# A change to a kernel

A Trainium2 kernel in Tile. Each change is traced through the code before it is run; then its result is given, and at the end why.

## The inputs

From the reference program:

~~~python
D_MODEL = 2048
BATCH = 1
SEQ = 256
DEPTH = 1
ATTN_WIDTH = D_MODEL // 2
ATTN_HEAD_DIM = 128
ATTN_HEADS = ATTN_WIDTH // ATTN_HEAD_DIM
DILATED_BRANCHES = ((128, 1), (512, 4), (2048, 16))
ROPE_THETA = 500000.0
ROPE_DIM = ATTN_HEAD_DIM // 4
HG_WIDTH = D_MODEL - ATTN_WIDTH
HG_EXPAND = 128
HG_HEADS = HG_WIDTH // HG_EXPAND
HG_CHUNK = 64
MIX_WIDTH = ATTN_WIDTH + HG_WIDTH
IN_COLS = 3 * ATTN_WIDTH + 4 * HG_WIDTH
D_FF = 4 * D_MODEL
N_MOD = 6
EPS = 1e-6
N_MIXERS = 3
SB_HEADS = 16
SB_HEAD_DIM = D_MODEL // SB_HEADS
SB_WIDTH = SB_HEADS * SB_HEAD_DIM
Q_BLOCK = 128
GM_CHUNK = 128
GM_GROUPS = 16
GM_WIDTH = D_MODEL
GM_GROUP_DIM = GM_WIDTH // GM_GROUPS
SSD_INNER = 2 * D_MODEL
SSD_HEAD_DIM = 64
SSD_HEADS = SSD_INNER // SSD_HEAD_DIM
SSD_GROUPS = 8
SSD_HPG = SSD_HEADS // SSD_GROUPS
SSD_STATE = 128
SSD_CONV = 4
SSD_CHUNK = 128
SSD_CONV_DIM = SSD_INNER + 2 * SSD_GROUPS * SSD_STATE
SSD_PROJ = SSD_INNER + SSD_CONV_DIM + SSD_HEADS
def setup_inputs(seed=0):
    out = dict(first_inputs(seed))
    for name, value in second_inputs(seed + 1).items():
        if name != "x":
            out[name + "_2"] = value
    return out
def setup_inputs(seed=0):
    import zlib
    import numpy as np
    out = dict(_drawn_inputs(seed))
    spreads = {}
    factors = {'norm1_w': 4.108,
     'q_norm_w': 8.0,
     'k_norm_w': 8.0,
     'attn_out_norm_w': 4.353,
     'hg_lb_logits': 6.899,
     'hg_norm_w': 6.569,
     'norm_mix_g_2': 4.396,
     'norm_mlp_g_2': 3.654,
     'sb_q_norm_g_2': 8.0,
     'sb_k_norm_g_2': 8.0}
    for name, (base, spread) in spreads.items():
        noise = np.random.default_rng([zlib.crc32(name.encode()), seed]).standard_normal(out[name].shape)
        drawn = base * np.exp(spread * noise) if base else spread * noise
        out[name] = __import__('jax').numpy.asarray(drawn.astype(out[name].dtype))
    for name, factor in factors.items():
        out[name] = (out[name] * factor).astype(out[name].dtype)
    return out
~~~

## The kernel

This version passes the check below.

~~~python
import math
from contextlib import ExitStack
import numpy as np
import concourse.bass as bass
import concourse.tile as tile
from concourse import mybir
from concourse._compat import with_exitstack
F32 = mybir.dt.float32
F32R = mybir.dt.float32r
I32 = mybir.dt.int32
U8 = mybir.dt.uint8
AF = mybir.ActivationFunctionType
ALU = mybir.AluOpType
AX = mybir.AxisListType
P = 128
T = 256
D = 2048
NK = D // P
DH = 128
EPS = 1e-6
NEG = -1.0e30
KC = 2
C_N1, C_N2, C_MIX, C_MLP, C_AO, C_LB = 0, 16, 32, 48, 64, 72
C_Q, C_K, C_HG, C_SQ, C_SK = 88, 89, 90, 91, 92
C_ALL = 93
PIECES = (25600.0, 134.0, 1.921875, 0.005126953125, 1.621246337890625e-05,
          4.190951585769653e-08, 8.822098607197404e-11, 9.325873406851315e-14)
TWO_PI = (6.28125, 0.0019350051879882812, 3.019813448190689e-07)
ROUND = 12582912.0
@with_exitstack
def kernel_body(ctx: ExitStack, tc: tile.TileContext, I: dict, out: bass.AP, dbg=None):
    nc = tc.nc
    V, S, G, TE = nc.vector, nc.scalar, nc.gpsimd, nc.tensor
    cp = ctx.enter_context(tc.tile_pool(name="cp", bufs=1))
    xp = ctx.enter_context(tc.tile_pool(name="xp", bufs=1))
    wp = ctx.enter_context(tc.tile_pool(name="wp", bufs=HL))
    tp = ctx.enter_context(tc.tile_pool(name="tp", bufs=WT))
    sp = ctx.enter_context(tc.tile_pool(name="sp", bufs=4))
    ap = ctx.enter_context(tc.tile_pool(name="ap", bufs=4))
    psA = ctx.enter_context(tc.tile_pool(name="psA", bufs=4, space=bass.MemoryType.PSUM))
    psB = ctx.enter_context(tc.tile_pool(name="psB", bufs=4, space=bass.MemoryType.PSUM))
    def big():
        return tp.tile([P, 1024], F32, tag="w", name="w")
    def bank():
        return psB.tile([P, 512], F32, tag="ps", name="ps")
    def small(n, dt=F32):
        return sp.tile([P, n], dt, tag=f"s{n}", name=f"s{n}")
    def const(name, shape, dt=F32, tag=None):
        t = cp.tile(shape, dt, tag=tag or "c_" + name, name="c_" + name)
        nc.sync.dma_start(out=t, in_=I["const_" + name])
        return t
    def tap(name, t):
        if dbg is not None and name in dbg:
            nc.sync.dma_start(out=dbg[name], in_=t)
    ident = cp.tile([P, P], F32, name="ident")
    crow = big()[0:NK, 0:P]
    nc.sync.dma_start(out=crow, in_=I["c"].rearrange("a (k p) -> (a k) p", p=P))
    nc.scalar.dma_start(out=ident, in_=I["const_ident"])
    ones = cp.tile([P, P], F32, name="ones")
    V.memset(ones, 1.0)
    def logexp(after=None):
        if after is None:
            S.preload_act_table_set("natural_log_exp_and_others")
        else:
            with tc.issue_after(after.ins):
                S.preload_act_table_set("natural_log_exp_and_others")
    logexp()
    csil = cp.tile([P, NK], F32, name="csil")
    ps = bank()
    TE.transpose(ps[:, :NK], crow, ident[:NK, :NK])
    ctmp = small(NK)
    S.activation(ctmp, ps[:, :NK], AF.Exp, scale=-1.0)
    V.tensor_scalar(ctmp, ctmp, 1.0, None, ALU.add)
    V.reciprocal(ctmp, ctmp)
    V.tensor_tensor(csil, ps[:, :NK], ctmp, ALU.mult)
    x = xp.tile([P, 2, D], F32, name="x")
    cols = cp.tile([P, C_ALL], F32, name="cols")
    bcols = cp.tile([P, 6 * NK], F32, name="bcols")
    def col(at, k):
        return cols[:, at + k : at + k + 1]
    def x_input():
        for t in range(2):
            nc.sync.dma_start(out=x[:, t, :], in_=I["x"][0, t * P : (t + 1) * P, :])
    rows = big()[:, 0 : 2 * P]
    def small_loads():
        yield nc.sync.dma_start(out=rows[0 : 6 * NK, P : 2 * P], in_=I["b_ada"].rearrange("a (k p) -> (a k) p", p=P))
        for at, n, src in (
            (C_N1, 16, I["norm1_w"]), (C_N2, 16, I["norm2_w"]), (C_MIX, 16, I["norm_mix_g_2"]),
            (C_MLP, 16, I["norm_mlp_g_2"]), (C_AO, 8, I["attn_out_norm_w"]),
            (C_LB, 16, I["hg_lb_logits"]), (C_Q, 1, I["q_norm_w"]), (C_K, 1, I["k_norm_w"]),
            (C_HG, 1, I["hg_norm_w"]), (C_SQ, 1, I["sb_q_norm_g_2"]), (C_SK, 1, I["sb_k_norm_g_2"]),
        ):
            yield nc.sync.dma_start(out=rows[at : at + n, 0:P], in_=src.rearrange("a (k p) -> (a k) p", p=P))
    def small_columns():
        ps = bank()
        TE.transpose(ps[:, :C_ALL], rows[:C_ALL, 0:P], ident[:C_ALL, :C_ALL])
        TE.transpose(ps[:, P : P + 6 * NK], rows[: 6 * NK, P : 2 * P], ident[: 6 * NK, : 6 * NK])
        V.tensor_copy(cols, ps[:, :C_ALL])
        V.tensor_copy(bcols, ps[:, P : P + 6 * NK])
    def ada_steps(sec, done, halves=(0, 1), bias=False):
        for h in halves:
            acc = ap.tile([P, 1024], F32, tag="ada", name="ada")
            c = sec * D + h * 1024
            if bias:
                G.memset(acc, 0.0)
                nc.scalar.dma_start(out=acc[0:1, :], in_=I["b_ada"][0:1, c : c + 1024])
            for k in range(NK):
                w = wp.tile([P, 1024], F32, tag="raw", name="raw", bufs=RAW)
                nc.sync.dma_start(out=w, in_=I["w_ada"][0, k * P : (k + 1) * P, c : c + 1024])
                if k or bias:
                    V.scalar_tensor_tensor(acc, w, csil[:, k : k + 1], acc, ALU.mult, ALU.add)
                else:
                    V.tensor_scalar(acc, w, csil[:, k : k + 1], None, ALU.mult)
                yield
            done(acc, h)
    def sum_cols(res, acc, sec, k0, n):
        pt = bank()
        for j in range(n):
            TE.matmul(pt[:, j : j + 1], acc[:, j * P : (j + 1) * P], ones[:, 0:1], start=True, stop=True)
        V.tensor_tensor(res[:, k0 : k0 + n], pt[:, 0:n], bcols[:, sec * NK + k0 : sec * NK + k0 + n], ALU.add)
    done2 = []
    def ada_cols(res, sec, half=None):
        def done(acc, h):
            sum_cols(res, acc, sec, 8 * h, 8)
            if half is not None:
                half.append(h)
        return done
    def ada_rows(acc, h):
        for p in range(2):
            c = slice(p * 512, (p + 1) * 512)
            ps = bank()
            TE.matmul(ps, ones, acc[:, c], start=True, stop=True)
            S.copy(acc[:, c], ps)
        gates.append(acc)
    def gate_cols(i, b):
        return gates[2 * i + b // 2][:, (b % 2) * 512 : (b % 2 + 1) * 512]
    gates = []
    mod_scale = cp.tile([P, NK], F32, name="mod_scale")
    mod_shift = cp.tile([P, NK], F32, name="mod_shift")
    mod_a = cp.tile([P, NK], F32, name="mod_a")
    def ada_gain(at, k0=0, k1=NK):
        V.scalar_tensor_tensor(mod_a[:, k0:k1], mod_scale[:, k0:k1], 1.0, cols[:, at + k0 : at + k1],
                               ALU.add, ALU.mult)
    def rsqrt(ss, n, scale):
        m = small(n)
        V.tensor_scalar(m, ss, scale, EPS, ALU.mult, ALU.add)
        y = small(n)
        S.activation(y, m, AF.Ln)
        S.activation(y, y, AF.Exp, scale=-0.5)
        u = small(n)
        V.tensor_tensor(u, y, y, ALU.mult)
        V.scalar_tensor_tensor(u, u, -0.5, m, ALU.mult, ALU.mult)
        V.scalar_tensor_tensor(y, u, 1.5, y, ALU.add, ALU.mult)
        return y
    ada_queue, side_queue = [], []
    rate = {"ada": 0.0, "side": 0.0}
    due = {"ada": 0.0, "side": 0.0}
    def step(queue):
        while queue:
            try:
                next(queue[0])
                return
            except StopIteration:
                queue.pop(0)
    def ada_tick():
        step(ada_queue)
    def tick():
        for name, queue in (("ada", ada_queue), ("side", side_queue)):
            due[name] += rate[name]
            while due[name] >= 1.0:
                due[name] -= 1.0
                step(queue)
    def drain(queue):
        while queue:
            step(queue)
    def chunk(w, r0, c0):
        raw = wp.tile([P, KC, 512], F32, tag="raw", name="raw", bufs=RAW)
        nc.sync.dma_start(
            out=raw, in_=w[r0 : r0 + KC * P, c0 : c0 + 512].rearrange("(j p) n -> p j n", p=P)
        )
        hi = wp.tile([P, KC, 512], F32R, tag="hi", name="hi")
        lo = wp.tile([P, KC, 512], F32R, tag="lo", name="lo")
        with tc.high_priority(offset=AHEAD):
            S.copy(hi, raw)
            V.tensor_tensor(lo, raw, hi.bitcast(F32), ALU.subtract)
        return hi, lo
    def banks2():
        return [psA.tile([P, 512], F32, tag="acc", name="acc") for _ in range(2)]
    def gemm(xh, xl, w, r0, c0, accs, kr=(0, NK), first=True, last=True):
        for k0 in range(kr[0], kr[1], KC):
            hi, lo = chunk(w, r0 + k0 * P, c0)
            for t in range(2):
                for j in range(KC):
                    k = k0 + j
                    a, b = xh[:, k, t * P : (t + 1) * P], xl[:, k, t * P : (t + 1) * P]
                    TE.matmul(accs[t], a, hi[:, j, :], start=first and k == kr[0], stop=False, skip_group_check=True)
                    TE.matmul(accs[t], a, lo[:, j, :], start=False, stop=False, skip_group_check=True)
                    TE.matmul(accs[t], b, hi[:, j, :], start=False, stop=last and k == kr[1] - 1, skip_group_check=True)
            tick()
    def gemm_t(xh, xl, w, r0, c0, accs, kr=(0, NK), first=True, last=True):
        for k0 in range(kr[0], kr[1], KC):
            hi, lo = chunk(w, r0 + k0 * P, c0)
            for m in range(4):
                o = accs[m // 2][:, (m % 2) * T : (m % 2 + 1) * T]
                for j in range(KC):
                    k = k0 + j
                    a, b = hi[:, j, m * P : (m + 1) * P], lo[:, j, m * P : (m + 1) * P]
                    TE.matmul(o, a, xh[:, k, :], start=first and k == kr[0] and m % 2 == 0, stop=False, skip_group_check=True)
                    TE.matmul(o, a, xl[:, k, :], start=False, stop=False, skip_group_check=True)
                    TE.matmul(o, b, xh[:, k, :], start=False, stop=last and k == kr[1] - 1, skip_group_check=True)
            tick()
    def transposes(dst, src):
        TE.transpose(dst, src, ident)
    def split_cols(ps, yh, yl, k, g):
        for j in range(2):
            p = ps[:, j * T : (j + 1) * T]
            S.activation(yh[:, k + j, :], p, AF.Copy, scale=col(g, k + j))
            V.scalar_tensor_tensor(
                yl[:, k + j, :], p, col(g, k + j), yh[:, k + j, :].bitcast(F32), ALU.mult, ALU.subtract
            )
    def block_transposed(b, src=None):
        if src is None:
            src = [x[:, t, b * 512 : (b + 1) * 512] for t in range(2)]
        for h in range(2):
            ps = bank()
            for j in range(2):
                k = 2 * h + j
                for t in range(2):
                    transposes(ps[:, j * T + t * P : j * T + (t + 1) * P], src[t][:, k * P : (k + 1) * P])
            yield 4 * b + 2 * h, ps
    def block_sumsq(b, ss):
        for t in range(2):
            j = big()
            S.activation(
                j[:, 0:512], x[:, t, b * 512 : (b + 1) * 512], AF.Square,
                accum_out=ss[:, t * 4 + b : t * 4 + b + 1],
            )
    def row_rsqrt(ss):
        s2 = small(2)
        V.tensor_reduce(s2, ss.rearrange("p (t b) -> p t b", t=2), AX.X, ALU.add)
        return rsqrt(s2, 2, 1.0 / D)
    def block_raw(b, src=None):
        t = big()
        for k, ps in block_transposed(b, src):
            S.copy(t[:, (k % 4) * T : (k % 4 + 2) * T], ps)
        return t
    def norm_full(ss):
        r = row_rsqrt(ss)
        d = big()[:, 0:T]
        ps = bank()
        for t in range(2):
            V.tensor_scalar(d[:, t * P : (t + 1) * P], ident, r[:, t : t + 1], None, ALU.mult)
            TE.matmul(ps[:, t * P : (t + 1) * P], ones, d[:, t * P : (t + 1) * P], start=True, stop=True)
        rb = cp.tile([P, T], F32, tag="rb", name="rb")
        S.copy(rb, ps[:, 0:T])
        return rb
    def norm_apply(raws, rb, yh, yl, ks=range(NK)):
        for k in ks:
            y = raws[k // 4][:, (k % 4) * T : (k % 4 + 1) * T]
            V.scalar_tensor_tensor(y, y, mod_a[:, k : k + 1], rb, ALU.mult, ALU.mult)
            S.activation(yh[:, k, :], y, AF.Identity, bias=mod_shift[:, k : k + 1])
            V.scalar_tensor_tensor(
                yl[:, k, :], y, mod_shift[:, k : k + 1], yh[:, k, :].bitcast(F32), ALU.add, ALU.subtract
            )
    def pair(name):
        return [xp.tile([P, NK, T], F32R, tag=f"{name}{i}", name=f"{name}{i}") for i in range(2)]
    def head_norm(accs, r=None):
        ss = small(8)
        for t in range(2):
            for h in range(4):
                S.activation(sp.tile([P, P], F32, tag="junk", name="junk", bufs=2), accs[t][:, h * DH : (h + 1) * DH], AF.Square,
                             scale=1.0 if r is None else r[:, t : t + 1], accum_out=ss[:, t * 4 + h : t * 4 + h + 1])
        rr = rsqrt(ss, 8, 1.0 / DH)
        if r is not None:
            V.tensor_tensor(rr.rearrange("p (t h) -> p t h", t=2), rr.rearrange("p (t h) -> p t h", t=2),
                            r.unsqueeze(2).to_broadcast([P, 2, 4]), ALU.mult)
        y = big()
        for t in range(2):
            for h in range(4):
                S.activation(y[:, t * 512 + h * DH : t * 512 + (h + 1) * DH], accs[t][:, h * DH : (h + 1) * DH],
                             AF.Copy, scale=rr[:, t * 4 + h : t * 4 + h + 1])
        return y
    def heads_transposed(y, g):
        r = big()
        for h in range(2):
            ps = bank()
            for j in range(2):
                for t in range(2):
                    k = 2 * h + j
                    transposes(ps[:, j * T + t * P : j * T + (t + 1) * P],
                               y[:, t * 512 + k * P : t * 512 + (k + 1) * P])
            S.activation(r[:, h * 512 : (h + 1) * 512], ps, AF.Copy, scale=g)
        return r
    def scores(qT, kT, h):
        ps = bank()
        q, k = qT[:, h * T : (h + 1) * T], kT[:, h * T : (h + 1) * T]
        TE.matmul(ps[:, 0:P], q[:, 0:P], k[:, 0:P], start=True, stop=True)
        TE.matmul(ps[:, P : 3 * P], q[:, P:T], k, start=True, stop=True)
        return ps
    def probs_transposed(p):
        ps = bank()
        for i in range(3):
            transposes(ps[:, i * P : (i + 1) * P], p[:, i * P : (i + 1) * P])
        return ps
    xT = pair("xT")
    raws = []
    def first_norm():
        ss = small(8)
        for b in range(4):
            block_sumsq(b, ss)
        r = row_rsqrt(ss)
        for b in range(4):
            y = big()
            for t in range(2):
                S.activation(y[:, t * 512 : (t + 1) * 512], x[:, t, b * 512 : (b + 1) * 512], AF.Copy,
                             scale=r[:, t : t + 1])
            raws.append(block_raw(b, [y[:, t * 512 : (t + 1) * 512] for t in range(2)]))
    ready = []
    def first_scale(k0, k1):
        for k in range(k0, k1):
            y = raws[k // 4][:, (k % 4) * T : (k % 4 + 1) * T]
            S.activation(y, y, AF.Copy, scale=mod_a[:, k : k + 1])
    def first_apply(k0, k1):
        for k in range(k0, k1):
            y = raws[k // 4][:, (k % 4) * T : (k % 4 + 1) * T]
            S.activation(xT[0][:, k, :], y, AF.Identity, bias=mod_shift[:, k : k + 1])
            V.scalar_tensor_tensor(
                xT[1][:, k, :], y, mod_shift[:, k : k + 1], xT[0][:, k, :].bitcast(F32), ALU.add, ALU.subtract
            )
    def ada_first():
        for g, (k0, k1) in enumerate(GROUPS):
            n = (k1 - k0) * P
            kk = 1024 // n
            acc = big()
            for i, (sec, res) in enumerate(((1, mod_scale), (0, mod_shift))):
                a = acc[:, i * 512 : i * 512 + n]
                c = sec * D + k0 * P
                for k in range(0, NK, kk):
                    if (k // kk) % 2:
                        w = wp.tile([P, kk, n], F32, tag="raw", name="raw", bufs=RAW)
                    else:
                        w = ap.tile([P, kk, n], F32, tag="ada", name="ada")
                    nc.sync.dma_start(
                        out=w,
                        in_=I["w_ada"][0, k * P : (k + kk) * P, c : c + n].rearrange("(j p) n -> p j n", p=P),
                    )
                    for j in range(kk):
                        cc = csil[:, k + j : k + j + 1]
                        if k + j == 0:
                            V.tensor_scalar(a, w[:, j, :], cc, None, ALU.mult)
                        else:
                            V.scalar_tensor_tensor(a, w[:, j, :], cc, a, ALU.mult, ALU.add)
                    yield
                with tc.high_priority(offset=COLS):
                    sum_cols(res, a, sec, k0, k1 - k0)
                    if i == 0:
                        ada_gain(C_N1, k0, k1)
                        first_scale(k0, k1)
                    else:
                        first_apply(k0, k1)
            ready.append(g)
    ada_queue.append(ada_first())
    ada_queue.append(ada_steps(2, ada_rows, bias=True))
    for h in range(2):
        ada_queue.append(ada_steps(4, ada_cols(mod_scale, 4), [h]))
        ada_queue.append(ada_steps(3, ada_cols(mod_shift, 3, done2), [h]))
    for _ in range(XAT):
        ada_tick()
    x_input()
    first_norm()
    for i, _ in enumerate(small_loads()):
        if i % 2 and i < 2 * (SMALL - XAT):
            ada_tick()
    small_columns()
    w_in = I["w_in"][0]
    AQ, AK, AV, GQ, GF, GI, GG = (1024 * i for i in range(7))
    early = [(gemm_t, GF), (gemm_t, GQ), (gemm, GI), (gemm_t, GF + 512), (gemm_t, GQ + 512), (gemm, GI + 512),
             (gemm, AQ), (gemm, AK)]
    held = [xp.tile([P, 8, 512], F32, tag=f"yT{i}", name=f"held{i}") for i in range(2)]
    kept = {}
    for i, (_, c0) in enumerate(early):
        kept[c0] = [held[i // 4][:, (i % 4) * 2 + j, :] for j in range(2)]
    def seed(accs, kept):
        for a, o in zip(accs, kept):
            S.copy(a, o)
    rate["ada"] = EARLY
    for g, kr in enumerate(GROUPS[:-1]):
        while len(ready) <= g:
            ada_tick()
        for f, c0 in early:
            accs = banks2()
            if g:
                seed(accs, kept[c0])
            f(*xT, w_in, 0, c0, accs, kr=kr, first=g == 0)
            for o, a in zip(kept[c0], accs):
                S.copy(o, a)
    while len(ready) < len(GROUPS):
        ada_tick()
    posi = small(2, I32)
    for t in range(2):
        nc.sync.dma_start(out=posi[:, t : t + 1], in_=I["positions"][0, t * P : (t + 1) * P].unsqueeze(1))
    posf = sp.tile([P, 2], F32, tag="posf", name="posf", bufs=1)
    V.tensor_copy(posf, posi)
    invf = const("invf", [P, 16])
    cs = cp.tile([P, 2, 16], F32, name="cs")
    sn = cp.tile([P, 2, 16], F32, name="sn")
    ang, m, n, tmp, na = (sp.tile([P, 32], F32, tag="rope", name="rope", bufs=5) for _ in range(5))
    def rnd(o, a, scale):
        V.tensor_scalar(o, a, scale, ROUND, ALU.mult, ALU.add)
        V.tensor_scalar(o, o, -ROUND, None, ALU.add)
    def minus(o, a, c):
        V.tensor_scalar(tmp, a, c, None, ALU.mult)
        V.tensor_tensor(o, o, tmp, ALU.subtract)
    for t in range(2):
        V.tensor_scalar(ang[:, t * 16 : (t + 1) * 16], invf, posf[:, t : t + 1], None, ALU.mult)
    rnd(m, ang, 1.0 / (2 * math.pi * 4096))
    for c in PIECES[0:3]:
        minus(ang, m, c)
    rnd(na, ang, 1.0 / (2 * math.pi))
    minus(ang, na, TWO_PI[0])
    for c in PIECES[3:5]:
        minus(ang, m, c)
        rnd(n, ang, 1.0 / (2 * math.pi))
        minus(ang, n, TWO_PI[0])
        V.tensor_tensor(na, na, n, ALU.add)
    for c in TWO_PI[1:]:
        minus(ang, na, c)
    for c in PIECES[5:]:
        minus(ang, m, c)
    rnd(n, ang, 1.0 / (2 * math.pi))
    for c in TWO_PI:
        minus(ang, n, c)
    V.tensor_scalar(ang, ang, math.pi * (1 - 1e-7), -math.pi * (1 - 1e-7), ALU.min, ALU.max)
    S.activation(sn.rearrange("p t f -> p (t f)"), ang, AF.Sin)
    logexp(S.activation(tmp, ang, AF.Sin, scale=0.5))
    V.tensor_tensor(tmp, tmp, tmp, ALU.mult)
    V.tensor_scalar(cs.rearrange("p t f -> p (t f)"), tmp, -2.0, 1.0, ALU.mult, ALU.add)
    def rotation(name, at, scale):
        w = cp.tile([P, 32], F32, name="bc_" + name)
        nc.sync.dma_start(out=w, in_=I[name][:, 0:32].to_broadcast([P, 32]))
        rot = cp.tile([P, 4, 2, 16], F32, name="rot_" + name)
        for i, (z, o) in enumerate(((cs, 0), (sn, 16), (cs, 16), (sn, 0))):
            V.tensor_tensor(rot[:, i], z, w[:, o : o + 16].unsqueeze(1).to_broadcast([P, 2, 16]), ALU.mult)
        c = cp.tile([P, 1], F32, name="col_" + name)
        V.tensor_copy(c, col(at, 0))
        V.memset(c[0:32, :], 1.0)
        V.tensor_scalar(c, c, scale, None, ALU.mult)
        return rot, c
    qrot, qcol = rotation("q_norm_w", C_Q, DH ** -0.5)
    krot, kcol = rotation("k_norm_w", C_K, 1.0)
    dil_add = const("dil_add", [P, 3 * P], tag="add")
    lvl = cp.tile([P, 8, P], U8, name="lvl")
    lvi = tp.tile([P, 8, P], I32, tag="w", name="w")
    nc.sync.dma_start(out=lvi, in_=I["const_lvl"])
    V.tensor_copy(lvl, lvi)
    lb = cp.tile([P, 8], F32, name="lb")
    omlb = cp.tile([P, 8], F32, name="omlb")
    l0, l1 = cols[:, C_LB : C_LB + 8], cols[:, C_LB + 8 : C_LB + 16]
    mx, e0, e1 = small(8), small(8), small(8)
    V.tensor_tensor(mx, l0, l1, ALU.max)
    V.tensor_tensor(e0, l0, mx, ALU.subtract)
    V.tensor_tensor(e1, l1, mx, ALU.subtract)
    S.activation(e0, e0, AF.Exp)
    S.activation(e1, e1, AF.Exp)
    V.tensor_tensor(e1, e0, e1, ALU.add)
    V.reciprocal(e1, e1)
    V.tensor_tensor(lb, e0, e1, ALU.mult)
    V.tensor_scalar(omlb, lb, -1.0, 1.0, ALU.mult, ALU.add)
    def project(f, c0):
        accs = banks2()
        if c0 not in kept:
            f(*xT, w_in, 0, c0, accs)
            return accs
        seed(accs, kept[c0])
        f(*xT, w_in, 0, c0, accs, kr=GROUPS[-1], first=False)
        return accs
    def win(c0):
        return project(gemm, c0)
    def win_t(c0):
        return project(gemm_t, c0)
    def values(accs, r=None, scale=1.0):
        v = big()
        for t in range(2):
            if r is None:
                S.activation(v[:, t * 512 : (t + 1) * 512], accs[t], AF.Copy, scale=scale)
            else:
                S.activation(v[:, t * 512 : (t + 1) * 512], accs[t], AF.Copy, scale=r[:, t : t + 1])
        return v
    def act_of(accs, func):
        e = big()
        for i in range(2):
            ins = S.activation(e[:, i * 512 : (i + 1) * 512], accs[i], func)
        logexp(ins)
        return e
    def gates_of(g):
        f = act_of(win_t(GF + 512 * g), AF.Sigmoid)
        for h in range(4):
            c = f[:, h * T : (h + 1) * T]
            S.activation(c, c, AF.Identity, scale=omlb[:, 4 * g + h : 4 * g + h + 1],
                         bias=lb[:, 4 * g + h : 4 * g + h + 1])
        return f
    def hgrn(f, q, v, res):
        K = big()
        S.activation(K, f, AF.Identity, scale=-1.0, bias=1.0)
        Q = big()
        V.tensor_tensor(Q, q, f, ALU.mult)
        aT = big()
        G.memset(aT, 0.0)
        a3 = aT.rearrange("p (a b) -> p a b", a=8)
        yield
        def level(i, qq):
            n = P if i == 7 else P // 2
            for half in range(2):
                ps = bank()
                for j in range(4):
                    c = slice((half * 4 + j) * P, (half * 4 + j + 1) * P)
                    o = ps[:, j * n : (j + 1) * n]
                    m = qq[:, c]
                    if i < 7:
                        m = m.rearrange("p (n two h) -> p n two h", two=2, h=1 << i)[:, :, 1, :]
                        o = o.rearrange("p (n h) -> p n h", h=1 << i)
                    TE.matmul(o, K[:, c], m, start=True, stop=True)
                d3 = a3[:, half * 4 : half * 4 + 4, :]
                if i in (5, 6):
                    hh = 1 << i
                    p4 = ps[:, 0 : 4 * n].rearrange("p (a n h) -> p a n h", a=4, h=hh)
                    for u in range(0, P, 2 * hh):
                        S.copy(d3[u : u + hh, :, u + hh : u + 2 * hh], p4[u : u + hh, :, u // (2 * hh), :])
                elif i == 7:
                    V.copy_predicated(d3, lvl[:, i : i + 1, :].to_broadcast([P, 4, P]),
                                      ps.rearrange("p (a b) -> p a b", a=4))
                else:
                    hh = 1 << i
                    p4 = ps[:, 0 : 4 * n].rearrange("p (a n h) -> p a n h", a=4, h=hh)
                    mk = lvl[:, i, :].rearrange("p (n two h) -> p n two h", two=2, h=hh)[:, :, 1, :]
                    d5 = d3.rearrange("p a (n two h) -> p a n two h", two=2, h=hh)[:, :, :, 1, :]
                    V.copy_predicated(d5, mk.unsqueeze(1).to_broadcast([P, 4, n // hh, hh]), p4)
        level(7, q)
        yield
        gt = big()
        gate, at = f, 0
        for i in range(7):
            hh = 1 << i
            n = 1024 // (2 * hh)
            level(i, Q)
            yield
            k4 = K.rearrange("p (n two h) -> p n two h", two=2, h=hh)
            q4 = Q.rearrange("p (n two h) -> p n two h", two=2, h=hh)
            g3 = gate.rearrange("p (n two) -> p n two", two=2)
            V.tensor_tensor(k4[:, :, 0, :], k4[:, :, 0, :], g3[:, :, 1:2].to_broadcast([P, n, hh]), ALU.mult)
            V.tensor_tensor(q4[:, :, 1, :], q4[:, :, 1, :], g3[:, :, 0:1].to_broadcast([P, n, hh]), ALU.mult)
            if i < 6:
                up = gt[:, at : at + n]
                V.tensor_tensor(up, g3[:, :, 0], g3[:, :, 1], ALU.mult)
                gate, at = up, at + n
            yield
        psc = bank()
        for h in range(4):
            TE.matmul(psc[:, h * P : (h + 1) * P], K[:, h * T : h * T + P], Q[:, h * T + P : (h + 1) * T],
                      start=True, stop=True)
        aC = big()[:, 0:512]
        S.copy(aC, psc)
        yield
        os = [bank(), bank()]
        for h in range(4):
            d = slice(h * DH, (h + 1) * DH)
            TE.matmul(os[0][:, d], aT[:, 2 * h * P : (2 * h + 1) * P], v[:, d], start=True, stop=True)
            TE.matmul(os[1][:, d], aC[:, d], v[:, d], start=True, stop=False)
            TE.matmul(os[1][:, d], aT[:, (2 * h + 1) * P : (2 * h + 2) * P], v[:, 512 + h * DH : 512 + (h + 1) * DH],
                      start=False, stop=True)
        res.append(head_norm(os))
        yield
    def hgrn_out(e, ho, g):
        o = ho[g]
        V.tensor_tensor(o, o, e, ALU.mult)
        yield
        for h in range(2):
            ps = bank()
            for j in range(2):
                for t in range(2):
                    k = 2 * h + j
                    transposes(ps[:, j * T + t * P : j * T + (t + 1) * P],
                               o[:, t * 512 + k * P : t * 512 + (k + 1) * P])
            k = 8 + 4 * g + 2 * h
            pv = ps.rearrange("p (a b) -> p a b", a=2)
            S.activation(mT[0][:, k : k + 2, :], pv, AF.Copy, scale=col(C_HG, 0))
            V.scalar_tensor_tensor(mT[1][:, k : k + 2, :], pv, col(C_HG, 0), mT[0][:, k : k + 2, :].bitcast(F32),
                                   ALU.mult, ALU.subtract)
            yield
    def rope(y, rot):
        v = y.rearrange("p (t h d) -> p t h d", t=2, h=4)
        a, b = v[:, :, :, 0:16], v[:, :, :, 16:32]
        ca, sb, cb, sa = (rot[:, i].unsqueeze(2).to_broadcast([P, 2, 4, 16]) for i in range(4))
        t = big()
        t1, t2, t3, t4 = (t[:, i * 128 : (i + 1) * 128].rearrange("p (t h d) -> p t h d", t=2, h=4) for i in range(4))
        V.tensor_tensor(t1, a, ca, ALU.mult)
        V.tensor_tensor(t2, b, sb, ALU.mult)
        V.tensor_tensor(t3, b, cb, ALU.mult)
        V.tensor_tensor(t4, a, sa, ALU.mult)
        V.tensor_tensor(a, t1, t2, ALU.subtract)
        V.tensor_tensor(b, t3, t4, ALU.add)
    def rotated(y, rot, c):
        rope(y, rot)
        yield
        return heads_transposed(y, c)
    def attention(g, yq, yk, v, at):
        qT = yield from rotated(yq, qrot, qcol)
        yield
        kT = yield from rotated(yk, krot, kcol)
        yield
        for pr in range(2):
            s = big()[:, 0:768]
            for j in range(2):
                ps = scores(qT, kT, 2 * pr + j)
                V.tensor_tensor(s[:, j * 384 : (j + 1) * 384], ps[:, 0:384], dil_add, ALU.add)
            s3 = s.rearrange("p (h s) -> p h s", h=2)
            yield
            nm = small(4)
            V.tensor_reduce(nm[:, 0:2], s3[:, :, 0:P], AX.X, ALU.max, negate=True)
            V.tensor_reduce(nm[:, 2:4], s3[:, :, P : 3 * P], AX.X, ALU.max, negate=True)
            l = small(4)
            for j in range(2):
                S.activation(s3[:, j, 0:P], s3[:, j, 0:P], AF.Exp, bias=nm[:, j : j + 1],
                             accum_out=l[:, j : j + 1])
                S.activation(s3[:, j, P : 3 * P], s3[:, j, P : 3 * P], AF.Exp, bias=nm[:, 2 + j : 3 + j],
                             accum_out=l[:, 2 + j : 3 + j])
            rl = small(4)
            V.reciprocal(rl, l)
            yield
            po = bank()
            pT = big()
            for j in range(2):
                h = 2 * pr + j
                ps = probs_transposed(s3[:, j, :])
                p = pT[:, j * 384 : (j + 1) * 384]
                S.copy(p, ps[:, 0:384])
                v0, v1 = v[:, h * DH : (h + 1) * DH], v[:, 512 + h * DH : 512 + (h + 1) * DH]
                TE.matmul(po[:, j * P : (j + 1) * P], p[:, 0:P], v0, start=True, stop=True)
                TE.matmul(po[:, T + j * P : T + (j + 1) * P], p[:, P : 2 * P], v0, start=True, stop=False)
                TE.matmul(po[:, T + j * P : T + (j + 1) * P], p[:, 2 * P : 3 * P], v1, start=False, stop=True)
            for t in range(2):
                for j in range(2):
                    c = g * 512 + (2 * pr + j) * DH
                    S.activation(at[t][:, c : c + DH], po[:, t * T + j * P : t * T + (j + 1) * P], AF.Copy,
                                 scale=rl[:, 2 * t + j : 2 * t + j + 1])
            yield
    def attention_out(at):
        ssa = small(2)
        for t in range(2):
            j = big()
            S.activation(j, at[t], AF.Square, accum_out=ssa[:, t : t + 1])
        r = rsqrt(ssa, 2, 1.0 / 1024)
        for t in range(2):
            V.tensor_scalar(at[t], at[t], r[:, t : t + 1], None, ALU.mult)
        yield
        for h in range(4):
            ps = bank()
            for j in range(2):
                for t in range(2):
                    k = 2 * h + j
                    transposes(ps[:, j * T + t * P : j * T + (t + 1) * P], at[t][:, k * P : (k + 1) * P])
            split_cols(ps, mT[0], mT[1], 2 * h, C_AO)
            yield
    ho = []
    rate["ada"], rate["side"] = ADA, SIDE
    f = gates_of(0)
    q = act_of(win_t(GQ), AF.Silu)
    v = values(win(GI), scale=DH ** -0.5)
    side_queue.append(hgrn(f, q, v, ho))
    v = values(win(AV))
    at = [big(), big()]
    side_queue.append(attention(0, head_norm(win(AQ)), head_norm(win(AK)), v, at))
    yq = head_norm(win(AQ + 512))
    f = gates_of(1)
    q = act_of(win_t(GQ + 512), AF.Silu)
    v = values(win(GI + 512), scale=DH ** -0.5)
    side_queue.append(hgrn(f, q, v, ho))
    yk = head_norm(win(AK + 512))
    mT = pair("yT")
    v = values(win(AV + 512))
    side_queue.append(attention(1, yq, yk, v, at))
    side_queue.append(attention_out(at))
    for g in range(2):
        e = act_of(win(GG + 512 * g), AF.Silu)
        side_queue.append(hgrn_out(e, ho, g))
    drain(side_queue)
    tap("mh", mT[0].bitcast(F32))
    ss = small(8)
    raws = []
    for b in range(4):
        accs = banks2()
        gemm(*mT, I["w_out"][0], 0, b * 512, accs)
        with tc.high_priority(offset=CHAIN[0]):
            gate = gate_cols(0, b)
            c = slice(b * 512, (b + 1) * 512)
            tm = big()
            for t in range(2):
                V.tensor_tensor(tm[:, t * 512 : (t + 1) * 512], accs[t], gate, ALU.mult)
                V.tensor_tensor(x[:, t, c], x[:, t, c], tm[:, t * 512 : (t + 1) * 512], ALU.add)
            block_sumsq(b, ss)
            raws.append(block_raw(b))
    tap("x1", x)
    xT = pair("xT")
    with tc.high_priority(offset=CHAIN[1]):
        rb = norm_full(ss)
    def second_apply(h):
        while len(done2) <= h:
            ada_tick()
        with tc.high_priority(offset=CHAIN[2]):
            ada_gain(C_N2, 8 * h, 8 * h + 8)
            norm_apply(raws, rb, *xT, ks=range(8 * h, 8 * h + 8))
    second_apply(0)
    def ffn(xT, w1, w2, done, halfway=None):
        facc = None
        for c in range(4):
            hT = pair("yT")
            pend = []
            if c == 0 and halfway is not None:
                for b in range(2):
                    pend.append(banks2())
                    gemm_t(*xT, w1, 0, b * 512, pend[b], kr=(0, 8), last=False)
                halfway()
            for b in range(4):
                if b < len(pend):
                    accs = pend[b]
                    gemm_t(*xT, w1, 0, b * 512, accs, kr=(8, 16), first=False)
                else:
                    accs = banks2()
                    gemm_t(*xT, w1, 0, c * D + b * 512, accs)
                for i in range(2):
                    k = b * 4 + i * 2
                    r = big()[:, 0:512].rearrange("p (a b) -> p a b", a=2)
                    S.activation(r, accs[i].rearrange("p (a b) -> p a b", a=2), AF.Relu)
                    V.tensor_tensor(r, r, r, ALU.mult)
                    S.copy(hT[0][:, k : k + 2, :], r)
                    V.tensor_tensor(hT[1][:, k : k + 2, :], r, hT[0][:, k : k + 2, :].bitcast(F32), ALU.subtract)
            if facc is None:
                facc = [big() for _ in range(4)]
            for b in range(4):
                accs = banks2()
                gemm(*hT, w2, c * D, b * 512, accs)
                for t in range(2):
                    f = facc[b][:, t * 512 : (t + 1) * 512]
                    if c == 0:
                        S.copy(f, accs[t])
                    else:
                        V.tensor_tensor(f, f, accs[t], ALU.add)
                if c == 3:
                    done(b, facc[b])
    ada_queue.append(ada_steps(5, ada_rows, bias=True))
    xT2 = []
    ss2 = small(8)
    def next_block(b, g):
        block_sumsq(b, ss2)
        for k, ps in block_transposed(b):
            split_cols(ps, xT2[0], xT2[1], k, g)
    def done1(b, f):
        if b == 0:
            xT2.extend(pair("xT"))
        c = slice(b * 512, (b + 1) * 512)
        for t in range(2):
            ft = f[:, t * 512 : (t + 1) * 512]
            V.tensor_tensor(ft, ft, gate_cols(1, b), ALU.mult)
            V.tensor_tensor(x[:, t, c], x[:, t, c], ft, ALU.add)
        next_block(b, C_MIX)
    def halfway():
        second_apply(1)
        rate["ada"] = 0.25
    rate["ada"] = LATE
    ffn(xT, I["w_ff1"][0], I["w_ff2"][0], done1, halfway)
    tap("x2", x)
    r1 = sp.tile([P, 2], F32, tag="r1", name="r1", bufs=1)
    V.tensor_copy(r1, row_rsqrt(ss2))
    sqcol = cp.tile([P, 1], F32, name="sqcol")
    V.tensor_scalar(sqcol, col(C_SQ, 0), DH ** -0.5, None, ALU.mult)
    sb_add = const("sb_add", [P, 3 * P], tag="add")
    wqkv = I["sb_w_qkv_2"][0]
    xT = list(xT2)
    oT = pair("yT")
    def sproj(c0):
        accs = banks2()
        gemm(*xT, wqkv, 0, c0, accs)
        return accs
    def stick(g):
        qT = heads_transposed(head_norm(sproj(512 * g), r1), sqcol)
        kT = heads_transposed(head_norm(sproj(D + 512 * g), r1), col(C_SK, 0))
        v = values(sproj(2 * D + 512 * g), r1)
        for pr in range(2):
            z = big()[:, 0:768]
            for j in range(2):
                ps = scores(qT, kT, 2 * pr + j)
                V.tensor_tensor(z[:, j * 384 : (j + 1) * 384], ps[:, 0:384], sb_add, ALU.add)
            e = big()[:, 0:768]
            S.activation(e, z, AF.Abs)
            S.activation(e, e, AF.Exp, scale=-1.0)
            S.activation(e, e, AF.Ln, bias=1.0)
            nl = big()[:, 0:768]
            V.scalar_tensor_tensor(nl, z, 0.0, e, ALU.max, ALU.add)
            V.scalar_tensor_tensor(z, z, 0.0, e, ALU.min, ALU.subtract)
            sc = big()[:, 0:772].rearrange("p (h s) -> p h s", h=2)
            z3 = z.rearrange("p (h s) -> p h s", h=2)
            n3 = nl.rearrange("p (h s) -> p h s", h=2)
            V.memset(sc[:, :, P : P + 1], 0.0)
            V.memset(sc[:, :, 385:386], 0.0)
            for j in range(2):
                for a, o, ln in ((0, 0, P), (P, P + 1, T)):
                    V.tensor_tensor_scan(
                        sc[:, j, o : o + ln][:, ::-1], ones[:, 0:1].to_broadcast([P, ln]),
                        n3[:, j, a : a + ln][:, ::-1], 0.0, ALU.mult, ALU.add,
                    )
            V.tensor_tensor(z3[:, :, 0:P], z3[:, :, 0:P], sc[:, :, 1 : P + 1], ALU.subtract)
            V.tensor_tensor(z3[:, :, P : 3 * P], z3[:, :, P : 3 * P], sc[:, :, P + 2 : 386], ALU.subtract)
            S.activation(z, z, AF.Exp)
            aT = big()
            po = bank()
            for j in range(2):
                h = 2 * pr + j
                ps = probs_transposed(z3[:, j, :])
                a = aT[:, j * 384 : (j + 1) * 384]
                S.copy(a, ps[:, 0:384])
                v0, v1 = v[:, h * DH : (h + 1) * DH], v[:, 512 + h * DH : 512 + (h + 1) * DH]
                TE.matmul(po[:, j * T : (j + 1) * T], v0, a[:, 0:T], start=True, stop=False)
                TE.matmul(po[:, j * T + P : (j + 1) * T], v1, a[:, T : 3 * P], start=False, stop=True)
            k = 4 * g + 2 * pr
            pv = po.rearrange("p (a b) -> p a b", a=2)
            S.copy(oT[0][:, k : k + 2, :], pv)
            V.tensor_tensor(oT[1][:, k : k + 2, :], pv, oT[0][:, k : k + 2, :].bitcast(F32), ALU.subtract)
    for g in range(4):
        stick(g)
    tap("oh", oT[0].bitcast(F32))
    ss2 = small(8)
    xT2 = pair("xT")
    wo = I["sb_w_o_2"][0]
    pend = {}
    for b in range(4):
        if b == 0:
            for bb in range(2):
                pend[bb] = banks2()
                gemm(*oT, wo, 0, bb * 512, pend[bb], kr=(0, 12), last=False)
        if b in pend:
            accs = pend.pop(b)
            gemm(*oT, wo, 0, b * 512, accs, kr=(12, 16), first=False)
        else:
            accs = banks2()
            gemm(*oT, wo, 0, b * 512, accs)
        c = slice(b * 512, (b + 1) * 512)
        for t in range(2):
            V.tensor_tensor(x[:, t, c], x[:, t, c], accs[t], ALU.add)
        next_block(b, C_MLP)
    tap("x3", x)
    r2 = sp.tile([P, 2], F32, tag="r2", name="r2", bufs=1)
    r = row_rsqrt(ss2)
    V.tensor_tensor(r2, r, r, ALU.mult)
    def done2(b, f):
        c = slice(b * 512, (b + 1) * 512)
        for t in range(2):
            V.scalar_tensor_tensor(x[:, t, c], f[:, t * 512 : (t + 1) * 512], r2[:, t : t + 1], x[:, t, c],
                                   ALU.mult, ALU.add)
            nc.sync.dma_start(out=out[0, t * P : (t + 1) * P, c], in_=x[:, t, c])
    ffn(xT2, I["mlp_w_in_2"][0], I["mlp_w_out_2"][0], done2)
SIDE = 1.25
AHEAD = 400
CHAIN = (400, 400, 400)
COLS = 200
EARLY = 1.0
XAT = 4
SMALL = 7
GROUPS = [(0, 4), (4, 8), (8, 12), (12, 16)]
RAW = 7
HL = 4
WT = 10
ADA = 0.86
LATE = 1.5
def constants():
    t = np.arange(P)
    tt = np.concatenate([np.repeat(t[:, None], P, 1), np.repeat(t[:, None] + P, 2 * P, 1)], 1)
    ss = np.concatenate([np.arange(P), np.arange(2 * P)])[None, :]
    d = tt - ss
    mul = ((d >= 0) & (d <= 128)) * 1 + ((d >= 0) & (d % 4 == 0)) * 1 + ((d >= 0) & (d % 16 == 0)) * 1
    lvl = np.zeros((P, 8, P), np.int32)
    s, q = t[:, None], t[None, :]
    for i, h in enumerate((1, 2, 4, 8, 16, 32, 64)):
        lvl[:, i, :] = (s // (2 * h) == q // (2 * h)) & (s % (2 * h) < h) & (q % (2 * h) >= h)
    lvl[:, 7, :] = s == q
    inv = np.array([1.0, 0.44036659598350525, 0.1939227432012558, 0.08539710193872452, 0.03760603070259094,
                    0.016560440883040428, 0.007292664609849453, 0.0032114461064338684, 0.0014142135623842478,
                    0.0006227724370546639, 0.00027424818836152554, 0.00012076973507646471,
                    5.3182957344688475e-05, 2.34199997066753e-05, 1.0313385246263351e-05, 4.541670477919979e-06],
                   np.float32)
    return {
        "ident": np.eye(P, dtype=np.float32),
        "invf": np.ascontiguousarray(np.broadcast_to(inv, (P, 16))),
        "dil_add": np.where(mul > 0, np.log(np.maximum(mul, 1)), NEG).astype(np.float32),
        "lvl": lvl,
        "sb_add": np.where(d > 0, 0.0, NEG).astype(np.float32),
    }
_INS = ["x", "c", "positions", "norm1_w", "w_ada", "b_ada", "w_in", "q_norm_w", "k_norm_w", "attn_out_norm_w",
        "hg_lb_logits", "hg_norm_w", "w_out", "norm2_w", "w_ff1", "w_ff2", "norm_mix_g_2", "norm_mlp_g_2",
        "sb_w_qkv_2", "sb_q_norm_g_2", "sb_k_norm_g_2", "sb_w_o_2", "mlp_w_in_2", "mlp_w_out_2"]
def kernel(**inputs):
    import concourse.bacc as _bacc
    from concourse.bass_utils import run_bass_kernel_spmd as _run
    nc = _bacc.Bacc("TRN2", target_bir_lowering=False, num_devices=1)
    arrays, args = {}, {}
    data = {n: np.ascontiguousarray(inputs[n]) for n in _INS}
    data.update({"const_" + n: a for n, a in constants().items()})
    for name, a in data.items():
        arrays[f"in_{name}_dram"] = a
        args[name] = nc.dram_tensor(
            f"in_{name}_dram", a.shape, mybir.dt.from_np(a.dtype), kind="ExternalInput"
        ).ap()
    o = nc.dram_tensor("out_0_dram", (1, T, D), F32, kind="ExternalOutput").ap()
    with tile.TileContext(nc) as tc:
        kernel_body(tc, args, o)
    r = _run(nc, [arrays], core_ids=[0])
    return r.results[0]["out_0_dram"]
~~~

## The check

Each version is built for the chip and then run in the instruction-level simulator with its race detector on. The run must end, and the outputs must be finite and agree with the reference within bounds. A version can fail by a data race, a semaphore race, a deadlock, NaN or inf, wrong values, a read of memory that it has not written, or a refusal by the build. The simulator fills memory that was never written with NaN and refuses most reads of bytes that still belong to an earlier tile. Tile gives a tile its slot at its first write; tiles of one tag take their slots in the order in which the code first writes them, while other ready work may be reordered; a deadlock over slots is found when the kernel is built.

## Change 1, to the kernel above

~~~diff
--- before.py
+++ after.py
@@ -374,12 +374,19 @@
     small_columns()
     w_in = I["w_in"][0]
     AQ, AK, AV, GQ, GF, GI, GG = (1024 * i for i in range(7))
-    early = [(gemm_t, GF), (gemm_t, GQ), (gemm, GI), (gemm_t, GF + 512), (gemm_t, GQ + 512), (gemm, GI + 512),
-             (gemm, AQ), (gemm, AK)]
+    order = [(gemm_t, GF), (gemm_t, GQ), (gemm, GI), (gemm, AV), (gemm, AQ), (gemm, AK), (gemm, AQ + 512),
+             (gemm_t, GF + 512), (gemm_t, GQ + 512), (gemm, GI + 512), (gemm, AK + 512), (gemm, AV + 512),
+             (gemm, GG), (gemm, GG + 512)]
+    early = order[:BLOCKS]
     held = [xp.tile([P, 8, 512], F32, tag=f"yT{i}", name=f"held{i}") for i in range(2)]
     kept = {}
     for i, (_, c0) in enumerate(early):
-        kept[c0] = [held[i // 4][:, (i % 4) * 2 + j, :] for j in range(2)]
+        j = i - (BLOCKS - 8)
+        if j < 0:
+            t = big()
+            kept[c0] = [t[:, h * 512 : (h + 1) * 512] for h in range(2)]
+        else:
+            kept[c0] = [held[j // 4][:, (j % 4) * 2 + h, :] for h in range(2)]
     def seed(accs, kept):
         for a, o in zip(accs, kept):
             S.copy(a, o)
@@ -865,6 +872,7 @@
 EARLY = 1.0
 XAT = 4
 SMALL = 7
+BLOCKS = 10
 GROUPS = [(0, 4), (4, 8), (8, 12), (12, 16)]
 RAW = 7
 HL = 4
~~~

### Trace

1. Hunks in order.
 - `early` becomes `order[:BLOCKS]`: GF, GQ, GI, AV, AQ, AK, AQ+512, GF+512, GQ+512, GI+512. AV, AQ+512 newly enter.
 - `kept`: blocks 0 and 1 go to `big()` tiles (pool `tp`, tag `w`, 10 slots of [P,1024] F32). The other eight go to `held` (tags `yT0`, `yT1`).
 - `BLOCKS = 10`, a module constant. No semaphore is named; PSUM still comes from `banks2()`.

2. Indices. With `j = i - 2`, i=0 and 1 give -2 and -1, so big tiles halved as 0:512 and 512:1024. For i=2, `held[0][:, 0..1]`; i=5, `held[0][:, 6..7]`; i=6, `held[1][:, 0..1]`; i=9, `held[1][:, 6..7]`. All eight pairs are distinct and within [P,8,512].

3. Is any kept half read before it is written? At g=0 no seed runs, and `S.copy(o, a)` writes both halves with F32 [P,512] from PSUM. From g=1 on `seed` reads them. `project` tests `c0 not in kept` and finishes with `kr=GROUPS[-1], first=False`. A seed followed by `start=False` relies on has_written: the PSUM page of the Trainium skill says engine writes leave the bits alone, so they must already be set. Can a bit be clear in a reused bank? In `gemm_t` the start at m=0 clears the whole bank, but the m=0 and m=1 matmuls between them write all 512 columns and set the bits again; `gemm` writes 512 columns each time. Each psA bank has received such a full group before any seed, since the g=0 blocks rotate through the pool.

4. Do the `yT` slots return in time? The last held read is `win(GI + 512)`, printed before `mT = pair("yT")`. It closes there.

5. Ada ticks. Ten blocks of two chunks give 20 ticks per group. Seven ticks precede, and the `while` brings them to 17, where group 0 is ready; after the three groups they stand at 37, 57, 77. Groups 1, 2 and 3 are ready at 33, 49 and 65. From 65 on `ada_steps(2)` has run 13 of 16 steps of its first half, in one `ada` slot. `first_apply` is emitted before each use, so nothing is read early.

6. Tag `w` during the early phase: four `raws`, an `acc` or two, two kept tiles, so at most 8 of 10.

7. The side queue is the other thing that moves: a kept block gives 2 ticks instead of 8, at rate 1.25. `due["side"]` starts at 0. GF, GQ, GI leave 0.5 with an empty queue. After hgrn 0 is appended: AV 3 steps, AQ 2, AK 3, AQ+512 2, GF+512 3, GQ+512 2, GI+512 3, total 18, remainder 0. `hgrn` yields 1 (start) + 1 (level 7) + 14 + 1 + 1 = 18 times, so hgrn 0 has just appended its result.

8. Live `w` tiles over that stretch. kGF and kGQ free at their seeds. After the f1 write: v0, K, Q, aT, gt, vA, yq0, yk0, yq1, f1 = 10. Then q1 would be the eleventh. Does it stick? At that point 15 steps are done; step 16 is the i=6 pair of multiplies on K and Q, the last readers of `gt`, and writes no new `w` tile. Ready work may pass q1, so `gt` frees and q1 gets its slot. Step 17's psc matmuls free K and Q before `aC` is written; step 18 frees aT, aC and v0. With v1 the live set is vA, yq0, yk0, yq1, f1, q1, ho0, v1 = 8.

9. `win(AK + 512)` is a full block: 8 ticks, 10 steps. Step 19 ends hgrn 0 and starts attention 0, so these are its ten yields A1 to A10. Each rope scratch makes 9. qT replaces yq0 and kT replaces yk0. At A7 s and pT make 10, then free for at[0] and at[1]: vA, qT, kT, yq1, f1, q1, ho0, v1, at0, at1 = 10. At A8 s is an eleventh. Its two `scores` calls only need PSUM banks and are the last readers of qT and kT, so two slots free before the add writes s. A10 frees vA, s and pT. Live: yq1, f1, q1, ho0, v1, at0, at1 = 7; then `yk = head_norm(win(AK + 512))` makes 8.

10. `win(AV + 512)`: its first tick finishes attention 0 and starts hgrn 1 in the same `step`. K is 9, Q is 10, aT is the eleventh. The level 7 matmuls read K and q1 into two psB banks without needing aT, and are q1's last readers; q1 frees and aT takes the slot. Live now, exactly 10: yq1, yk1, at0, at1, ho0, v1, f1, K, Q, aT.

11. Fourth step of hgrn 1: `V.tensor_tensor(up, g3[:, :, 0], g3[:, :, 1], ALU.mult)` is the first write of `gt`, an eleventh tile. Who can free a slot before it?
 - f1: that same instruction reads it as `gate`, so it stays.
 - K, Q, aT, v1: read in levels 1 to 6, psc and the os matmuls; K and Q at later levels are scaled by gates held in `gt`.
 - yq1, yk1: read by attention 1, whose `rope` first writes a `w` scratch and so comes after `gt` in the tag's order.
 - at0, at1: last read in `attention_out`, after attention 1 has written its columns.
 - ho0: last read in `hgrn_out`, which multiplies by `e`, a later `w` tile.
 None can go first. The wait closes on itself.

12. Does the former order meet the same set? There AV gave hgrn 0 ten steps, and AQ+512 ten more, so attention 0 ended by GQ+512 and hgrn 1 ran B1 to B10 inside `win(AK + 512)`, before yk1 was written. At `gt` it held yq1, at0, at1, ho0, v1, f1, K, Q, aT and gt: 10, an exact fit. Now yk1 comes first, which is the one tile too many.

13. Remaining: engines and operands of the new copies are legal (ScalarE between PSUM and SBUF, F32). No data race or numeric fault was found.

14. Weighing: three eleventh-tile spots (q1, s, aT) clear through reordering, but `gt` of the second hgrn cannot, on any schedule that keeps first writes of a tag in code order. The forecast is a slot deadlock on tag `w`, found when the kernel is built.

Verdict before the run: it deadlocks (chance of passing: 5 in 100).

### Result

The version deadlocked.

~~~text
DeadlockException: Deadlock detected!
Tile c_sb_add_11912 (needed by I-11913, InstDMACopy from kernel.py::50) is waiting for a slot of tag 'add' of pool 'cp' (bufs=1); all of that tag's slots are held by c_dil_add_2236.
Tile w_3546 (needed by I-3582, InstTensorTensor from kernel.py::561) is waiting for a slot of tag 'w' (without tag= or offset=, a tile's tag is its name) of pool 'tp' (bufs=10); all of that tag's slots are held by w_2540, w_2541, w_2824, w_2929, w_3121, w_3130, w_3455, w_3486, w_3488, w_3490.
Tile acc_4016 (needed by I-4024, InstMatmult from kernel.py::196) is waiting for a slot of tag 'acc' (without tag= or offset=, a tile's tag is its name) of pool 'psA' (bufs=4); all of that tag's slots are held by acc_3466, acc_3467, acc_3712, acc_3713.
Tile hi_4165 (needed by I-4167, InstTensorCopy from kernel.py::184) is waiting for a slot of tag 'hi' (without tag= or offset=, a tile's tag is its name) of pool 'wp' (bufs=4); all of that tag's slots are held by hi_4020, hi_4048, hi_4082, hi_4112.
Tile raw_4434 (needed by I-4435, InstDMACopy from kernel.py::109) is waiting for a slot of tag 'raw' (without tag= or offset=, a tile's tag is its name) of pool 'wp' (bufs=7); all of that tag's slots are held by raw_4163, raw_4193, raw_4221, raw_4264, raw_4374, raw_4395, raw_4416.
If the tiles on a line above must be live at the same time, raise bufs= for their tag or give some of them another tag.
  line 921, in kernel: with tile.TileContext(nc) as tc:
~~~

## Trying a fix

Trace step 11 found it: w_3546 is the second hgrn's gt, I-3582 is the `up` product, and its ten listed holders match step 10's set, yk1 included. A repair must again emit ten hgrn steps before yk1, as step 12 describes.

~~~diff
--- before.py
+++ after.py
@@ -683,5 +683,8 @@
     v = values(win(GI + 512), scale=DH ** -0.5)
     side_queue.append(hgrn(f, q, v, ho))
-    yk = head_norm(win(AK + 512))
+    accs = win(AK + 512)
+    for _ in range(BLOCKS):
+        step(side_queue)
+    yk = head_norm(accs)
     mT = pair("yT")
     v = values(win(AV + 512))
~~~

AK+512's ticks end attention 0; ten more steps bring hgrn 1 to its tenth. gt then meets exactly ten live tiles, and f1 frees before yk1 is written. The side queue therefore rejoins the former order from yk1 on, so AV+512 again finishes hgrn 1. The two acc banks wait longer, but side steps take none. The exact fit of ten and a fault hidden later are the remaining risks; they look modest. Chance of passing: 88 in 100.

The patched version passed the check.

The run confirms that ten side steps before `yk` end the deadlock and that both kept blocks stay; it was not run on a chip. The patch cures the fault and gives up pacing: those steps come in one burst. `range(BLOCKS)` equals the missing count only by coincidence, so another `BLOCKS` needs a recount. Nor must a repair emit ten steps, as the try says: `gt` is first written in the fourth step of hgrn 1, by the `up` product that is also the last reader of `f1`, so this fault asks only for those four before `yk`; ten restores the former pacing. In "exactly ten live tiles" the tenth is `gt` itself, beside nine others. In the cause, "match step 10's set" is firm for the count; the message gives only ids, so the names are likely.

## Why change 1 failed

The rule, from the message and the build's slot order, is that with `bufs=10` an eleventh `w` tile waits until a holder's last reader has run; here every such reader depends on `gt` or on a later `w` tile. Before the change, longer projections had paced hgrn 1 past its first `gt` write, so `f1` was free before `yk1` came.

On a chip. The build stops while the instructions are being ordered, so no program exists and nothing reaches a chip.

The trace in hindsight. The cause was reached correctly. Step 11 decided it, by showing for each holder why it cannot free before `gt`. Steps 7 to 10 supply the arithmetic, and it recounts. Step 12 also holds for the order before the change: 10 + 3 + 2 + 10 + 3 makes 28.

The passing run agrees: the patched version restores the order of step 12 for hgrn 1 and `yk1`, leaves `bufs=10` alone, and builds. That the slots of q1, s and aT clear by reordering, as steps 8 to 10 say, is borne out by the message of the failed build: its holders, as identified above, include `aT`, and the tiles of a tag get their slots in code order, so `q1` and `s` had theirs before it. The patched version meets only the spots of `q1` and `s`; without `yk1`, its `aT` is the tenth tile.

To carry over. When a change shortens the projections that drive a tick-paced side queue, recount which side step each later tile meets, and list the live tiles of the shared tag at every first write: a set that fitted exactly overflows if one long-lived result moves ahead of a scratch tile.
